# A change to a kernel

A Trainium2 kernel in Tile. Each change is traced through the code before it is run; then its result is given, and at the end why.

## The inputs

From the reference program:

~~~python
D_MODEL = 1024
BATCH = 1
SEQ = 512
DEPTH = 1
EPS = 1e-6
D_FF = 2816
FFN_RES_WEIGHT = 0.5
CONV_DIM = D_MODEL
CONV_K = 3
GLA_HEADS = 4
GLA_DK = D_MODEL // 2 // GLA_HEADS
GLA_DV = D_MODEL // GLA_HEADS
GLA_QK = GLA_HEADS * GLA_DK
GLA_V = GLA_HEADS * GLA_DV
GATE_RANK = 16
GATE_TAU = 16.0
CHUNK = 64
IN_SIZES = (CONV_DIM, CONV_DIM, CONV_DIM, GLA_QK, GLA_QK, GLA_V, GATE_RANK, GLA_V, D_MODEL, D_MODEL)
IN_COLS = sum(IN_SIZES)
SPLIT_POINTS = tuple(int(s) for s in np.cumsum(IN_SIZES)[:-1])
kernel_name = 'hybrid_conv_gla_macaron_block'
_drawn_inputs = setup_inputs
def setup_inputs(seed: int = 0) -> dict:
    key = jax.random.key(seed)
    ks = jax.random.split(key, 20)
    f32 = jnp.float32
    def nrm(k, shape, fan_in):
        return jax.random.normal(k, shape, f32) * (fan_in ** -0.5)
    def gain(k, shape):
        return 1.0 + 0.02 * jax.random.normal(k, shape, f32)
    L = DEPTH
    return {
        'x': jax.random.normal(ks[0], (BATCH, SEQ, D_MODEL), f32),
        'norm_ffn1_g': gain(ks[1], (L, D_MODEL)),
        'ffn1_w_gu': nrm(ks[2], (L, D_MODEL, 2 * D_FF), D_MODEL),
        'ffn1_w_down': nrm(ks[3], (L, D_FF, D_MODEL), D_FF),
        'norm_mix_g': gain(ks[4], (L, D_MODEL)),
        'w_in': nrm(ks[5], (L, D_MODEL, IN_COLS), D_MODEL),
        'conv_w': nrm(ks[6], (L, CONV_K, CONV_DIM), CONV_K),
        'gate_w_up': nrm(ks[7], (L, GATE_RANK, GLA_QK), GATE_RANK),
        'gate_b': 0.1 * jax.random.normal(ks[8], (L, GLA_QK), f32),
        'gla_norm_g': gain(ks[9], (L, GLA_V)),
        'w_out_conv': nrm(ks[10], (L, CONV_DIM, D_MODEL), CONV_DIM),
        'w_out_gla': nrm(ks[11], (L, GLA_V, D_MODEL), GLA_V),
        'w_o': nrm(ks[12], (L, D_MODEL, D_MODEL), D_MODEL),
        'norm_ffn2_g': gain(ks[13], (L, D_MODEL)),
        'ffn2_w_gu': nrm(ks[14], (L, D_MODEL, 2 * D_FF), D_MODEL),
        'ffn2_w_down': nrm(ks[15], (L, D_FF, D_MODEL), D_FF),
        'final_norm_g': gain(ks[16], (D_MODEL,)),
    }
def setup_inputs(seed=0):
    import zlib
    import numpy as np
    out = dict(_drawn_inputs(seed))
    spreads = {}
    factors = {'norm_ffn1_g': 4.843,
     'norm_mix_g': 2.903,
     'gate_b': 4.974,
     'gla_norm_g': 101.154,
     'norm_ffn2_g': 36.029,
     'final_norm_g': 23.427}
    for name, (base, spread) in spreads.items():
        noise = np.random.default_rng([zlib.crc32(name.encode()), seed]).standard_normal(out[name].shape)
        drawn = base * np.exp(spread * noise) if base else spread * noise
        out[name] = __import__('jax').numpy.asarray(drawn.astype(out[name].dtype))
    for name, factor in factors.items():
        out[name] = (out[name] * factor).astype(out[name].dtype)
    return out
~~~

## The kernel

This version passes the check below. Parts that the changes do not touch are left out, as marked.

~~~python
from contextlib import ExitStack
import concourse.bass as bass
import concourse.tile as tile
from concourse import mybir
from concourse.masks import make_identity
from concourse._compat import with_exitstack
F32 = mybir.dt.float32
F32R = mybir.dt.float32r
I32 = mybir.dt.int32
AF = mybir.ActivationFunctionType
ALU = mybir.AluOpType
ENG = mybir.EngineType
P = 128
S = 512
D = 1024
KD = D // P
DFF = 2816
KF = DFF // P
# ... lines 19 to 24 left out
NTB = S // P
EPS = 1e-6
TAU = 16.0
CB, CC, CU, QO, KO, VO = 0, 1024, 2048, 3072, 3584, 4096
# ... lines 29 to 34 left out
def k_parts(kt):
    return [(k0, min(8, kt - k0)) for k0 in range(0, kt, 8)]
def single(mat, kt, col):
    return [(mat, k0, nk, (col,), P) for k0, nk in k_parts(kt)]
def group(mat, kt, cols, slow=False):
    parts = [(0, 1), (1, 1)] if slow else [(0, 2)]
    parts += [(k0, 2) for k0 in range(2, kt, 2)]
    return [(mat, k0, nk, tuple(cols), P) for k0, nk in parts]
def full(mat, kt):
    return [(mat, k, 1, (0,), 1024) for k in range(kt)]
def unit_cols(u):
    return u[2] * len(u[3]) * u[4]
HW = 256
def order(firsts):
    seq = []
    n = len(firsts)
    for i, s in enumerate(firsts):
        if i == 0:
            seq += [(s, "m1"), (s, "p2")]
        seq += [(s, "q6"), (s, "p5"), (s, "q7")]
        if i + 1 < n:
            t = firsts[i + 1]
            seq += [(t, "m1"), (s, "p4")]
            seq += [(t, "p2"), (s, "p3")] if i + 2 < n else [(s, "p3")]
        else:
            seq += [(s, "p2"), (s, "p4"), (s, "p3")]
    return seq
PLAIN1, PLAIN2 = 4, 4
PLAN = []
STEPS = []
ENDS = []
def units(us):
    for u in us:
        STEPS.append((len(PLAN), None))
        PLAN.append(u)
def sets(mat, pairs):
    firsts = []
    for cols in pairs:
        firsts.append(len(PLAN))
        PLAN.extend((mat, 4 * j, 4, (c,), HW) for c in cols for j in range(2))
    STEPS.extend(order(firsts))
# ... lines 76 to 81 stand in the diff
        subs = []
        for u in range(2):
            subs.append(len(PLAN))
            PLAN.extend((mat, 8 * w + 4 * j + 2 * u, 2, (col + 512 * c,), 512)
                        for c in range(2) for j in range(2))
        for p in SEQ:
            STEPS.extend((n, p) for n in subs)
def ffn_plan(up, down, plain, slow):
    units(group(up, KD, (0, DFF, P, DFF + P), slow))
    for f in range(2, plain):
        units(single(up, KD, f * P))
        units(single(up, KD, DFF + f * P))
    sets(up, [(s * HW, DFF + s * HW) for s in range(plain // 2, KF // 2)])
    wide_sets(down, WIDE)
    units(full(down, KF)[8 * WIDE :])
    ENDS.append(len(STEPS))
def mixer_plan():
    units(group("w_in", KD, (QO, KO, QO + P, KO + P)))
    for h in (2, 3):
        units(single("w_in", KD, QO + h * P))
        units(single("w_in", KD, KO + h * P))
    wide_sets("w_in", 1, VO)
    base = {"ga": GA, "gb": GB, "cb": CB, "r": RO}
    sets("w_in", [(CC + i * HW, CU + i * HW) if n == "conv" else
                  (base[n] + 2 * i * HW, base[n] + (2 * i + 1) * HW) for n, i in MSETS])
    for d in range(KD):
        units(single("w_out_conv", KD, d * P))
    sets("w_out_gla", [(4 * i * P, (4 * i + 2) * P) for i in range(2)])
# ... lines 110 to 112 left out
    ENDS.append(len(STEPS))
# ... lines 114 to 119 left out
def block_kernel(ctx: ExitStack, tc: tile.TileContext, xT, vecs, gf, gup, wgl, wts, out):
# ... lines 121 to 125 left out
    cnt = [0]
    pools = {}
    def phase(odd, **bufs):
        stack = ExitStack()
        for n, b in bufs.items():
            pools[n] = stack.enter_context(
                tc.tile_pool(name=n if n != "small" else odd, bufs=b, reuse_waits="tile"))
        return stack
    def tile_of(pool, shape, dtype=F32):
        cnt[0] += 1
        return pools[pool].tile(shape, dtype, tag=pool, name=f"{pool}{cnt[0]}")
    def T(dtype=F32):
        return tile_of("tp", [P, S], dtype)
    def MM():
        cnt[0] += 1
        return ps.tile([P, S], F32, tag="mm", name=f"mm{cnt[0]}")
    def AUX():
        cnt[0] += 1
        return pa.tile([P, S], F32, tag="aux", name=f"aux{cnt[0]}")
    ones = front.tile([P, P], F32, tag="ones", name="ones")
    fill = front.tile([P, 24], F32, tag="fill", name="fill")
    nc.gpsimd.memset(fill, 0.0)
    nc.gpsimd.memset(ones, 1.0)
    warm = AUX()
    for i in range(WARM):
        nc.tensor.matmul(warm[:, :P], ones, ones, start=True, stop=True)
    warm_act = front.tile([P, 1], F32, tag="warm_act", name="warm_act")
    nc.scalar.activation(warm_act, ones[:, 0:1], AF.Silu)
    vec = front.tile([P, NVEC], F32, tag="vec", name="vec")
    nc.scalar.dma_start(vec, vecs)
    dram = ctx.enter_context(tc.tile_pool(name="dram", bufs=1, space=bass.MemoryType.DRAM))
    def big(name):
        return keep.tile([P, KD, S], F32, tag="X", name=name)
    XS = [big("X")]
    x = [XS[0][:, k] for k in range(KD)]
    for n, b in (("wh", 3), ("wl", 3), ("op", 14)):
        pools[n] = ctx.enter_context(tc.tile_pool(name=n, bufs=b))
    acc_row = ctx.enter_context(tc.tile_pool(name="acc_row", bufs=1))
    class Weights:
        def __init__(self, ahead):
            self.ahead = ahead
            self.issued = 0
            self.taken = 0
            self.end = 0
            self.ready = []
# ... lines 171 to 178 stand in the diff
                if p == "m1":
                    after = STEPS[i - 1][1] is not None and PLAN[STEPS[i - 1][0]][4] > HW
                    wait = PLAN[n][4] == HW and after
                    self.loads.setdefault(max(lo, i - (8 if wait else first)), []).append(n)
                    first = 6
                    self.sums.setdefault(max(lo + 3, i - 3), []).append(n)
            self.fetch(lo)
        def fetch(self, at):
# ... lines 187 to 213 stand in the diff
                raw = self.raw[n]
            else:
                a11, a12, a21, a22, s3 = self.raw[n]
                raw = {"m1": a11, "p2": a12, "q6": a11, "p5": a21, "q7": s3, "p4": a22,
                       "p3": a12}[p]
            late = at >= len(STEPS) - TAIL or ENDS[0] - TAIL <= at < ENDS[0] - 2
            h = tile_of("op" if late else "wh", [P, 1024], F32R)
            l = tile_of("op" if late else "wl", [P, 1024], F32R)
            self.cast = nc.scalar.copy(h[:, :w], raw[:, :w]).ins
# ... lines 223 to 229 stand in the diff
            self.ready.append((h, l))
        def take(self, unit=None):
            n, p = STEPS[self.taken]
            assert unit is None or PLAN[n] == unit, (PLAN[n], unit)
            while self.issued < self.end and self.issued <= self.taken + self.ahead:
                self.issue()
            self.taken += 1
            return self.ready.pop(0)
    W = Weights(2)
    ident = front.tile([P, P], F32, tag="ident", name="ident")
# ... lines 240 to 257 stand in the diff
        n = len(cols)
        for u in group(mat, kt, cols, slow):
            h, l = W.take(u)
            for i in range(u[2]):
                k = u[1] + i
                for j, (w, a) in enumerate(((h, ah), (h, al), (l, ah))):
                    for c in range(n):
                        s = (i * n + c) * P
                        nc.tensor.matmul(o[c], w[:, s : s + P], a[k], start=k == 0 and j == 0,
                                         stop=k == kt - 1 and j == 2)
                if extra is not None:
                    extra(k)
        return o
    def split(v):
        h = T(F32R)
        l = T(F32R)
        nc.scalar.copy(h, v)
        nc.vector.tensor_tensor(out=l, in0=v, in1=h.bitcast(F32), op=ALU.subtract)
        return h, l
    def halves(dtype):
        t = tile_of("op", [P, 1024], dtype)
        return t[:, :S], t[:, S:]
    class Norm:
        def __init__(self, goff):
            self.goff = goff
            self.h, self.l = [], []
        def add(self, k, sooner=False):
            xh, xl = self.h, self.l
            if k == 0:
                self.acc = acc_row.tile([P, S], F32, tag="acc", name=f"acc{self.goff}")
            if k % 2 == 0:
                xh.extend(halves(F32R))
                xl.extend(halves(F32R))
            g = vec[:, self.goff + k : self.goff + k + 1]
            if sooner and k == 0:
                nc.vector.tensor_scalar(out=xh[k], in0=x[k], scalar1=g, scalar2=None,
                                        op0=ALU.mult)
            else:
                nc.scalar.activation(xh[k], x[k], AF.Copy, scale=g)
            nc.vector.scalar_tensor_tensor(
                out=xl[k], in0=x[k], scalar=g, in1=xh[k].bitcast(F32),
                op0=ALU.mult, op1=ALU.subtract,
            )
            if k == 0:
                nc.scalar.activation(self.acc, x[k], AF.Square)
            else:
                sq = T()
                nc.scalar.activation(sq, x[k], AF.Square)
                nc.vector.tensor_tensor(out=self.acc, in0=self.acc, in1=sq, op=ALU.add)
        def finish(self):
            return rstd_rows([self.acc], D)[0]
    def rstd_rows(accs, width):
        n = len(accs)
        cnt[0] += 1
        i = cnt[0]
        def small(tag):
            t = front.tile([P, HEADS * 16], F32, tag=tag, name=f"{tag}{i}")
            return t[:, : 16 * n]
        v, s, r, q = small("st_v"), small("st_s"), small("st_r"), small("st_q")
        for a, acc in enumerate(accs):
# ... lines 318 to 332 left out
                t.rearrange("p (b c) -> p b c", c=32),
                r[:, 16 * a : 16 * (a + 1)].unsqueeze(2).to_broadcast([P, 16, 32]))
            row = acc_row.tile([P, S], F32, tag="row", name=f"row{i}") if n == 1 else T()
            nc.vector.transpose(row, t)
            rows.append(row)
        return rows
    def newton_rsqrt(r, v, s, q):
        nc.scalar.activation(s, v, AF.Sqrt)
        nc.vector.reciprocal(s, s)
        nc.vector.tensor_tensor(out=q, in0=s, in1=s, op=ALU.mult)
        nc.vector.tensor_tensor(out=q, in0=q, in1=v, op=ALU.mult)
        nc.vector.tensor_scalar(out=q, in0=q, scalar1=-0.5, scalar2=1.5,
                                op0=ALU.mult, op1=ALU.add)
        nc.vector.tensor_tensor(out=r, in0=s, in1=q, op=ALU.mult)
    def mul(out_, a, b, eng=None):
        (eng or nc.vector).tensor_tensor(out=out_, in0=a, in1=b, op=ALU.mult)
    class Set:
        def __init__(self, group_, done):
            self.group = group_
            self.done = done
            self.bank = {}
            self.v = {}
        def run(self, p):
            b = {"m1": "b", "p2": "a", "q6": "b", "p5": "c", "q7": "b", "p4": "b", "p3": "c"}[p]
            fresh = b not in self.bank
            if fresh:
                self.bank[b] = MM()
# ... lines 360 to 371 stand in the diff
            if p == "m1" and self.forked:
                self.bank["a"] = MM()
                nc.scalar.copy(self.bank["a"], o)
            elif p in ("m1", "q6", "q7"):
                v = T()
                nc.scalar.copy(v, o)
                self.v[p] = v
            self.done(self, p)
        def first(self):
            if self.forked:
                return self.bank["a"]
            t = T()
            nc.vector.tensor_tensor(out=t, in0=self.bank["a"], in1=self.v["m1"], op=ALU.add)
            return t
    class Operands:
        ORDER = ("m1", "p2", "p5", "q6", "q7", "p4", "p3")
        def __init__(self, b):
            self.b = b
            self.parts = {}
            self.sums = set()
        def sum(self, p):
            b = self.b
            v = b(*{"m1": (0, 0), "p2": (1, 0), "p5": (0, 0), "q6": (0, 0), "q7": (0, 1),
                    "p4": (1, 0), "p3": (1, 1)}[p])
            if p not in self.sums:
                self.sums.add(p)
                if p == "p5":
# ... lines 399 to 402 left out
                if p == "q7":
                    nc.vector.tensor_tensor(out=v, in0=b(1, 1), in1=v, op=ALU.subtract)
                if p == "p4":
# ... lines 406 to 408 left out
        def make(self, p):
            if p in self.parts:
                return
            i = self.ORDER.index(p)
# ... lines 413 to 415 left out
            h, l = (tile_of("op", [P, 1024], F32R) for _ in range(2))
            hv, lv = (t.rearrange("p (k t) -> p k t", t=HW) for t in (h, l))
# ... lines 418 to 422 left out
    class DownOperands:
# ... lines 424 to 432 left out
        def make(self, p):
            if p in self.parts:
                return
            b = self.b
            if p == "q6":
                self.minus(b(1, 1), b(0, 1))
            if p == "q7":
                self.minus(b(0, 1), b(0, 0))
            if p == "p4":
                self.minus(b(0, 1), b(1, 0))
            v = b(*{"m1": (0, 0), "p5": (0, 1), "q6": (0, 1), "p2": (1, 0), "q7": (0, 0),
                    "p3": (1, 1), "p4": (1, 0)}[p])
            h, l = (tile_of("op", [P, 1024], F32R) for _ in range(2))
            hv, lv = (t.rearrange("p (k t) -> p k t", t=HW) for t in (h, l))
            nc.scalar.copy(hv, v)
            nc.vector.tensor_tensor(out=lv, in0=v, in1=hv.bitcast(F32), op=ALU.subtract)
            self.parts[p] = (h, l)
        def get(self, p):
            return self.parts[p]
    def natural_set(ops, banks, done, ahead=1):
        used = {"a"}
        for at, p in enumerate(SEQ):
            for q in SEQ[at : at + ahead + 1]:
                ops.make(q)
            n = {"m1": "b", "p2": "a", "q6": "b", "p5": "c", "q7": "b", "p4": "b", "p3": "c"}[p]
            fresh = n not in used
            used.add(n)
            o = banks[n]
# ... lines 461 to 477 stand in the diff
        seq = []
        while STEPS[at + len(seq)][1] is not None and PLAN[STEPS[at + len(seq)][0]][4] == HW:
            seq.append(STEPS[at + len(seq)])
        sets = {n: None for n, _ in seq}
        number = {n: i for i, n in enumerate(sets)}
        for n, i in number.items():
            sets[n] = make(i)
            sets[n].forked = i > 0
        for i, (n, p) in enumerate(seq):
            for n_, p_ in seq[i : i + ahead + 1]:
                sets[n_].group.make(p_)
            sets[n].run(p)
            for f in hooks.get((number[n], p), ()):
                f()
    def ffn(up, down, norm, nxt, plain, at):
        xh, xl = norm.h, norm.l
        rows = []
        def finish(k):
            if k == at:
                rows.append(norm.finish())
        o = mm_group(up, KD, (0, DFF, P, DFF + P), xh, xl, extra=finish, slow=nxt is not None)
        row = rows[0]
        xn, xn_tile = {}, []
        def normed(j, l):
            if (j, l) not in xn:
                t = slice(l * HW, (l + 1) * HW)
                if not xn:
                    xn_tile.append(tile_of("hidw", [P, 4, 4, HW]))
# ... lines 506 to 515 left out
        hid = []
        wides = []
        def new_hid():
            i = len(hid)
            if i < 4 * WIDE:
                if i % 4 == 0:
                    wides.append(tile_of("hidw", [P, 8, S]))
                hid.append(wides[-1][:, 2 * (i % 4) : 2 * (i % 4) + 2])
            else:
                hid.append(tile_of("hid", [P, 2, S]))
            return hid[-1]
        def plain_pair(f, g, u):
# ... lines 528 to 533 left out
            mul(hid[-1][:, f % 2], s, t)
        xo.make("m1")
        plain_pair(0, o[0], o[1])
        xo.make("p2")
        plain_pair(1, o[2], o[3])
        for f in range(2, plain):
            g = mm_single(up, KD, f * P, xh, xl)
            u = mm_single(up, KD, DFF + f * P, xh, xl)
            if f == 2:
                xo.make("p5")
# ... lines 544 to 547 left out
        def down_operands(w):
            return DownOperands(
                lambda j, l: wides[w][:, 4 * j : 4 * j + 4, l * HW : (l + 1) * HW])
        def up_set(i):
            h = new_hid()
            def done(s, p):
                bank, v = s.bank, s.v
                if p == "p2":
                    s.g1 = T()
                    nc.scalar.activation(s.g1, s.first(), AF.Silu)
                if p == "q7":
                    u2 = T()
                    nc.vector.scalar_tensor_tensor(out=u2, in0=bank["c"], scalar=-1.0, in1=v["q7"],
                                                   op0=ALU.mult, op1=ALU.subtract)
                    s.u2 = u2
                if p == "p4":
                    nc.vector.scalar_tensor_tensor(
                        out=h[:, :, :HW], in0=pair(bank["b"]), scalar=-1.0, in1=pair(s.g1),
                        op0=ALU.mult, op1=ALU.mult)
                if p == "p3":
# ... lines 568 to 570 left out
                    mul(h[:, :, HW:], pair(s.u2), pair(g2))
                    if nxt is None and i < KD:
# ... lines 573 to 578 left out
        def pair(t):
            return t.rearrange("p (e t) -> p e t", t=HW)
        run_sets(up_set)
        def split_hid(k):
            h, l = (tile_of("op", [P, 2, S], F32R) for _ in range(2))
            t = hid[k // 2]
# ... lines 585 to 587 left out
        down_product(full(down, KF), split_hid, downs, nxt)
    def natural(i):
        X = XS[-1]
        o = AUX()
        for t in range(NTB):
            nc.tensor.transpose(o[:, t * P : (t + 1) * P], X[:, i, t * P : (t + 1) * P], ident)
        nc.scalar.copy(X[:, i], o)
    def down_product(us, split_hid, downs, nxt):
        X = XS[-1]
        def block(c, l):
            return X[:, 4 * c : 4 * c + 4, l * HW : (l + 1) * HW].rearrange(
# ... lines 599 to 601 left out
        S_ = {}
        def add(c, l, t, bank, scale):
            at = 2 * l + t, c
            if nxt is not None and at not in S_:
                S_[at] = T()
                nc.scalar.activation(S_[at], bank, AF.Copy, scale=2 * scale)
                return
            if nxt is not None:
                nc.vector.scalar_tensor_tensor(out=S_[at], in0=bank, scalar=2 * scale,
                                               in1=S_[at], op0=ALU.mult, op1=ALU.add)
                return
            x_ = block(c, l)[:, t]
            nc.vector.scalar_tensor_tensor(out=x_, in0=grid(bank), scalar=scale, in1=x_,
                                           op0=ALU.mult, op1=ALU.add)
        A = [MM(), MM()]
        def run_wide(w):
            banks = {"a": A, "b": [(MM, AUX)[w % 2]() for _ in range(2)], "c": [MM(), MM()]}
            def done(p, o):
                for t in range(2):
                    if p == "m1" and w == 0:
                        nc.scalar.copy(A[t], o[t])
                    elif p == "m1":
                        add(0, 0, t, o[t], 0.5)
                    elif p == "q6":
                        add(0, 1, t, o[t], 0.5)
                    elif p in ("p5", "q7"):
                        add(1, 1, t, o[t], -0.5)
                    elif p == "p4":
                        add(1, 0, t, o[t], -0.5)
                    elif p == "p3" and w < WIDE - 1:
                        add(0, 1, t, o[t], 0.5)
            natural_set(downs[w], banks, done)
            return banks["c"]
        for w in range(WIDE):
            C = run_wide(w)
        gr = []
        for e in range(0 if nxt else 2):
            g = acc_row.tile([P, S], F32, tag=("acc", "row")[e], name=f"gr{e}")
# ... lines 640 to 661 stand in the diff
            def back(i):
                o_ = MM()
                for t in range(NTB):
                    nc.tensor.transpose(o_[:, t * P : (t + 1) * P],
                                        S_[t, i // 4][:, i % 4 * P : (i % 4 + 1) * P], ident)
                nc.vector.scalar_tensor_tensor(out=x[i], in0=o_, scalar=0.5, in1=x[i],
                                               op0=ALU.mult, op1=ALU.add)
                nxt.add(i)
            for e in range(2):
                for t in range(NTB):
                    for i in range(TAIL):
                        mm(t, e, KF - TAIL + i, w[i], hl[i // 2])
                    if e == 1 and t % 2 == 0:
                        turned = halves(F32)
                    to = turned[t % 2] if e else S_[t, e]
                    nc.vector.tensor_tensor(out=to, in0=o[t][e], in1=S_[t, e], op=ALU.add)
                    S_[t, e] = to
                    if e == 1:
                        back(t)
            nxt.late = [lambda i=i: back(i) for i in range(NTB, KD)]
            return
        fin = []
        ys = [[] for _ in range(NTB)]
        def blocks(t):
            return t.rearrange("p (d i) -> p d i", i=P)
        last = NTB - 1
        def part(t, e, acc):
            for i in range(TAIL):
                mm(t, e, KF - TAIL + i, w[i], hl[i // 2])
# ... lines 691 to 710 left out
        def store(t):
# ... lines 712 to 716 left out
            (nc.scalar if t == last else nc.sync).dma_start(out[t, 1], ys[t][1])
        with tc.manual_schedule(engines={ENG.PE, ENG.DVE, ENG.Activation}):
            early = front.tile([P, 1], F32, tag="early", name="early")
            nc.scalar.activation(early, hl[-1][1][:, 1, 0:1].bitcast(F32), AF.Square)
            nc.scalar.activation(early, early, AF.Sqrt)
            for t in range(NTB):
# ... lines 723 to 732 left out
            store(last)
    def mixer(norm, nxt):
        xh, xl = norm.h, norm.l
        cpool = pools["small"]
        xs = dram.tile([KD, P, S], F32, tag="xs", name="xs")
        gates_d = {n: dram.tile([KD, P, S], F32, tag=n, name=n) for n in ("ga", "gb")}
        for k in range(NTB):
            nc.gpsimd.dma_start(xs[k], x[k])
        Y = [tile_of("y", [P, 2, S + 2]) for _ in range(4)]
# ... lines 742 to 745 left out
        QK = [two(0), two(1)] + [tile_of("qk", [P, 2, S]) for _ in range(2)]
        V0 = [two(2), two(3)]
        vt = [[V0[t // 2][:, t % 2] for t in range(NTB)],
              [tile_of("v", [P, S]) for _ in range(NTB)]]
        def G_tile(i, dtype=F32):
            cnt[0] += 1
            return pools["g"].tile([P, S], dtype, tag=f"g{i}", name=f"g{i}_{cnt[0]}")
        sc = pools["g"].tile([P, S], F32, tag="sc", name="sc")
        reset = pools["g"].tile([P, S], F32, tag="reset", name="reset")
        gup_w = pools["g"].tile([P, S], F32R, tag="gup_w", name="gup_w")
        glr = pools["g"].tile([P, S], F32R, tag="glr", name="glr")
# ... lines 757 to 788 left out
        def gate_k(k):
            if k < NTB:
                norm.late[k]()
                nc.gpsimd.dma_start(xs[NTB + k], x[NTB + k])
# ... lines 793 to 797 left out
        qk = mm_group("w_in", KD, (QO, KO, QO + P, KO + P), xh, xl, extra=gate_k)
# ... lines 799 to 809 left out
        for h in range(2):
            evac_q(h, qk[2 * h])
            evac_k(h, qk[2 * h + 1])
        X = XS[-1]
        done_k = set()
        def normed(j, l):
# ... lines 816 to 821 left out
            return X[:, 4 * j : 4 * j + 4, l * HW : (l + 1) * HW]
# ... lines 823 to 832 left out
        d2s = cpool.tile([P, NTB], F32, tag="d2", name="d2")
# ... lines 834 to 861 left out
        def bc(t):
            return t.unsqueeze(2).to_broadcast([P, NTB, CH])
# ... lines 864 to 875 left out
        def scores(h):
            q_, k_ = QK[h][:, 0], QK[h][:, 1]
            st = AUX()
            for t in range(NTB):
                b = slice(t * P, (t + 1) * P)
# ... lines 881 to 883 left out
            nc.vector.copy_predicated(
                sc.rearrange("p (b i) -> p b i", i=P),
                mask.unsqueeze(1).to_broadcast([P, NTB, P]),
                st.rearrange("p (b i) -> p b i", i=P),
            )
            n = NTB - 1
            tr = AUX()
            for t in range(n):
                b = slice(t * P, (t + 1) * P)
                nc.tensor.transpose(tr[:, b], KS[:, b], ident)
            nc.scalar.copy(E[:, : n * P], tr[:, : n * P])
        def state(h):
            v = vt[h // 2]
            for t in range(NTB - 1):
                if t % 2 == 0:
                    kv = AUX()
                hc = slice((t % 2) * DV, (t % 2) * DV + DV)
# ... lines 901 to 909 left out
        def output(h):
            v = vt[h // 2]
            for e in range(2):
                o = AUX()
                vc = (h % 2) * DV + e * P
                for t in range(NTB):
                    b = slice(t * P, (t + 1) * P)
# ... lines 917 to 936 left out
        def v_done(p, o):
            for t in range(2):
                if p == "m1":
                    nc.scalar.copy(A[t], o[t])
                elif p == "p2":
                    nc.scalar.copy(vt[0][t], o[t])
                elif p == "p5":
# ... lines 944 to 946 left out
                elif p == "q7":
# ... lines 948 to 950 left out
                elif p == "p3":
# ... lines 952 to 955 left out
            if p == "m1":
                scores(0)
        steps = [lambda: gates(0), decays, lambda: scale(0)]
        for h in range(2, HEADS):
            for c, evac in ((QO, evac_q), (KO, evac_k)):
# ... lines 961 to 963 left out
                if c == QO:
                    xo.make("p2" if h == 3 else "m1")
                elif h == 2:
                    xo.sum("p5")
# ... lines 968 to 976 left out
        chain = [(0, "q6", state, 0), (0, "q7", output, 0), (0, "p3", squares, 0),
                 (1, "q6", gates, 1), (1, "q7", None, 1), (1, "p4", scale, 1),
                 (2, "q6", scores, 1), (2, "q7", state, 1), (2, "p4", output, 1),
                 (3, "q6", squares, 1), (3, "q7", gates, 2), (3, "p3", None, 2),
                 (4, "q6", scale, 2), (4, "p3", scores, 2), (5, "q6", state, 2),
                 (5, "p4", output, 2), (5, "p3", squares, 2), (6, "q6", gates, 3),
                 (6, "q7", None, 3), (6, "p4", scale, 3), (7, "q6", scores, 3),
                 (7, "q7", state, 3), (7, "p4", output, 3), (8, "q6", squares, 3)]
        for n, p, f, h in chain:
            hooks[n, p] = [(lambda f=f, h=h: f(h)) if f else decays]
        hooks[2, "p3"] = [pads]
        def pair(t):
            return t.rearrange("p (e t) -> p e t", t=HW)
        def half(l):
            return slice(l * HW, (l + 1) * HW)
# ... lines 992 to 1007 left out
        def conv_done(i):
            def done(s, p):
                bank, v = s.bank, s.v
                u = Y[i][:, :, 2:]
                if p == "p2":
                    s.t1 = s.first()
# ... lines 1014 to 1016 left out
                if p == "q7":
                    s.u2 = T()
                    nc.vector.scalar_tensor_tensor(out=s.u2, in0=bank["c"], scalar=-1.0,
                                                   in1=v["q7"], op0=ALU.mult, op1=ALU.subtract)
                if p == "p4":
# ... lines 1022 to 1024 left out
                if p == "p3":
# ... lines 1026 to 1030 left out
        def cb_done(i):
            def done(s, p):
                bank, v = s.bank, s.v
                y = [Y[2 * i + a][:, :, 2:] for a in range(2)]
                if p == "p4":
# ... lines 1036 to 1040 left out
                if t is not None:
                    c = y[p == "q7"][:, :, half(p != "p2")]
                    mul(c, pair(t), c)
            return done
        def quarter(s, p):
            bank, v = s.bank, s.v
            if p not in ("p2", "q7", "p3"):
                return None
            if p == "p2":
                return s.first()
            t = T()
            if p == "q7":
                nc.vector.scalar_tensor_tensor(out=t, in0=bank["c"], scalar=-1.0, in1=v["q7"],
# ... lines 1054 to 1057 left out
        def act_done(func, use):
            def done(s, p):
                if p == "p4":
                    t = T()
                    nc.scalar.activation(t, s.bank["b"], func or AF.Copy, scale=-1.0)
                else:
                    t = quarter(s, p)
                    if t is None:
                        return
                    if p == "p2" and s.forked:
# ... lines 1068 to 1070 left out
                    elif func is not None:
                        nc.scalar.activation(t, t, func)
                use(int(p in ("p4", "q7")), int(p in ("q7", "p3")), t)
# ... lines 1074 to 1089 left out
        def make(n):
            name, i = MSETS[n]
            f = kinds[name](i)
            def done(s, p):
                if p in ("p2", "p5", "q7", "p4", "p3"):
# ... lines 1095 to 1099 left out
        def split_pair(v):
            h, l = (tile_of("op", [P, 2, S], F32R) for _ in range(2))
# ... lines 1102 to 1104 left out
        def parts(v):
            r = [hl for i in v for hl in split_pair(i)]
            return [a for a, _ in r], [b for _, b in r]
        def gate(name, d, l=None, t=None):
            t = T() if t is None else t
            if l is None:
# ... lines 1111 to 1115 left out
        def sigmoid(t):
            with tc.issue_after(W.cast):
# ... lines 1118 to 1126 left out
        AT = {3: "m1", 4: "p2", 6: "p5"}
        gb = {}
        ga = [gate("ga", d) for d in range(2)]
        x_old = [QK[2 + i][:, j] for i in range(2) for j in range(2)] + [
            pools["g"].tile([P, S], F32, tag=t, name=f"{t}_x") for t in ("sc", "reset", "gup_w", "glr")]
# ... lines 1132 to 1162 left out
        def gla_done(i):
            def done(s, p):
                if not (i == 1 and p in ("q6", "p5", "q7")):
                    finish_late()
                if p not in ("p2", "q7", "p4", "p3"):
                    return
                a, l = int(p in ("p4", "q7")), int(p in ("q7", "p3"))
                d = 4 * i + 2 * a
                g = gb[i, a, l]
                if p == "p4":
                    nc.vector.scalar_tensor_tensor(out=g, in0=s.bank["b"], scalar=-1.0, in1=g,
                                                   op0=ALU.mult, op1=ALU.mult)
                else:
                    mul(g, quarter(s, p), g)
                y = two(d // 2)
                nc.vector.tensor_tensor(out=y[:, :, half(l)], in0=y[:, :, half(l)], in1=pair(g),
                                        op=ALU.add)
                if p in ("p4", "p3"):
                    def f():
                        for j, (b, c) in enumerate(split_pair(y)):
                            m_h[d + j], m_l[d + j] = b, c
                    late.append(f)
            return done
        def reload():
            XS.append(big("X2"))
            x[:] = [XS[-1][:, k] for k in range(KD)]
        run_sets(lambda i: Set(oo, gla_done(i)), hooks={(0, "p3"): [reload]})
        finish_late()
        def evac(d, o):
            nc.vector.tensor_tensor(out=x[d], in0=o, in1=x_old[d], op=ALU.add)
            nxt.add(d)
        for d, o in enumerate(mm_group("w_o", KD, (0, P, 2 * P, 3 * P), m_h, m_l)):
            evac(d, o)
        for d in range(4, KD - 2):
# ... lines 1197 to 1203 stand in the diff
        for k in range(KD):
            nc.sync.dma_start(x[k], xT[k])
            if k < 2 or k == 3:
                W.issue()
        W.early = 5
        for k in range(KD):
# ... lines 1210 to 1216 stand in the diff
    with phase("small3", **FFN):
        W.phase(5)
        ffn("ffn2_w_gu", "ffn2_w_down", n2, None, PLAIN2, 5)
def kernel(**inputs):
    import numpy as _np
    import concourse.bacc as _bacc
    import concourse.tile as _tile
    from concourse import mybir as _mybir
    from concourse.bass_utils import run_bass_kernel_spmd as _run
    def cols(a):
        a = _np.asarray(a).reshape(-1, P)
        return a.T
    def block(u):
        mat, k0, nk, cs, w = u
        a = mats[mat]
        b = _np.stack([a[k0 * P : (k0 + nk) * P, c : c + w].reshape(nk, P, w) for c in cs], axis=1)
        return b.transpose(2, 0, 1, 3).reshape(-1)
    i = {n: _np.asarray(a) for n, a in inputs.items()}
    mats = {n: i[n][0] for n in ("ffn1_w_gu", "ffn1_w_down", "w_in", "w_out_conv", "w_out_gla",
                                 "w_o", "ffn2_w_gu", "ffn2_w_down")}
    arrays = {
        "xT": _np.ascontiguousarray(i["x"][0].T.reshape(KD, P, S)),
        "vecs": _np.ascontiguousarray(_np.concatenate(
            [cols(i[n]) for n in ("norm_ffn1_g", "norm_mix_g", "norm_ffn2_g",
                                  "gla_norm_g", "conv_w", "gate_b")], axis=1)),
        "gf": _np.ascontiguousarray(i["final_norm_g"].reshape(1, D)),
        "gup": _np.ascontiguousarray(i["gate_w_up"][0]),
# ... lines 1244 to 1250 left out
    args.append(nc.dram_tensor("y", (NTB, 2, P, 512), _mybir.dt.float32, kind="ExternalOutput").ap())
# ... lines 1252 to 1256 left out
~~~

## The check

Each version is built for the chip and then run in the instruction-level simulator with its race detector on. The run must end, and the outputs must be finite and agree with the reference within bounds. A version can fail by a data race, a semaphore race, a deadlock, NaN or inf, wrong values, a read of memory that it has not written, or a refusal by the build. The simulator fills memory that was never written with NaN and refuses most reads of bytes that still belong to an earlier tile. Tile gives a tile its slot at its first write; tiles of one tag take their slots in the order in which the code first writes them, while other ready work may be reordered; a deadlock over slots is found when the kernel is built. The race detector takes semaphore waits and drains, with what follows from them, as order. Queue order serves between TensorE's matmuls and transposes, except in the row-tile case below; on another engine it does not order a compute instruction's write after an earlier compute instruction's read, whatever the distance. It also counts as data races, when nothing orders them, two engines on one PSUM bank and 32-partition quadrant, reads included; two matmuls from different row tiles of one tiling mode into one bank and quadrant; and two Pool instructions in which different Q7 cores both read or both write the same 16 partitions, the cores being counted from each operand's start partition. A wait on an engine's compute instruction covers its earlier compute instructions. Most reads of SBUF or PSUM bytes last written under another tensor's name are refused, padding included.

## Change 1, to the kernel above

~~~diff
--- before.py
+++ after.py
@@ -76,6 +76,7 @@
 MSETS = [("ga", 0), ("gb", 0), ("ga", 1), ("conv", 0), ("gb", 1), ("conv", 1), ("conv", 2),
          ("conv", 3), ("cb", 0), ("cb", 1), ("r", 0), ("r", 1)]
 WIDE = 2
+SLOTS = 10
 SEQ = ("m1", "p5", "q6", "p2", "q7", "p3", "p4")
 def wide_sets(mat, n=1, col=0):
     for w in range(n):
@@ -171,8 +172,10 @@
             self.raw = {}
             self.loads = {}
             self.sums = {}
+            self.first = {}
         def phase(self, early, first=6):
             self.early = early
+            self.until = [-1] * SLOTS
             lo, self.end = self.end, [e for e in ENDS if e > self.end][0]
             for i in range(lo, self.end):
                 n, p = STEPS[i]
@@ -187,27 +190,44 @@
             inside = at < self.end and STEPS[at][1] is not None
             for n, p in STEPS[at : min(at + (3 if inside else self.early), self.end)]:
                 if p is None and n not in self.raw:
-                    self.raw[n] = self.dma(n)
+                    self.raw[n] = self.dma(n, STEPS.index((n, None)))
                 elif p is not None and not inside:
                     break
-        def dma(self, n):
+        def slot(self, until):
+            i = min(range(SLOTS), key=lambda j: self.until[j])
+            self.until[i] = until
+            cnt[0] += 1
+            return pools["f"].tile([P, 1024], F32, tag=f"f{i}", name=f"f{cnt[0]}")
+        def dma(self, n, until):
             u = PLAN[n]
             w = unit_cols(u)
             o = offset(n)
-            t = tile_of("f", [P, 1024])
+            t = self.slot(until)
             nc.sync.dma_start(t[:, :w], wts[o : o + P * w].rearrange("(p n) -> p n", p=P))
             return t
-        def add(self, out_, a):
-            nc.gpsimd.dma_start(out_, a, accum_op=ALU.add)
+        def load_set(self, n):
+            a = {p: STEPS.index((n, p)) for p in SEQ}
+            for i in range(self.issued, a["m1"]):
+                if STEPS[i][1] is None and STEPS[i][0] not in self.raw:
+                    self.raw[STEPS[i][0]] = self.dma(STEPS[i][0], i)
+            a21 = self.dma(n + 2, max(a["p5"], a["m1"] + 3))
+            a11 = self.dma(n, a["p2"] + 3)
+            a22 = self.dma(n + 3, a["p4"])
+            s3 = self.slot(a["q7"])
+            a12 = self.dma(n + 1, a["p3"])
+            self.raw[n] = [a11, a12, a21, a22, s3]
+        def add(self, out_, a, after=None):
+            with ExitStack() if after is None else tc.issue_after(after):
+                return nc.gpsimd.dma_start(out_, a, accum_op=ALU.add).ins
         def issue(self):
             at = self.issued
             self.fetch(at)
             for n in self.loads.get(at, ()):
-                self.raw[n] = [self.dma(n + i) for i in range(4)] + [tile_of("f", [P, 1024])]
+                self.load_set(n)
             for n in self.sums.get(at, ()):
                 a11, a12, a21, a22, s3 = self.raw[n]
                 nc.vector.tensor_tensor(out=s3, in0=a11, in1=a21, op=ALU.add)
-                self.add(a21, a22)
+                self.first[n] = self.add(a21, a22)
             n, p = STEPS[at]
             w = unit_cols(PLAN[n])
             if p is None:
@@ -223,7 +243,8 @@
             nc.vector.tensor_tensor(out=l[:, :w], in0=raw[:, :w], in1=h[:, :w].bitcast(F32),
                                     op=ALU.subtract)
             if p == "m1":
-                self.add(a11, a21)
+                twin = n + 4 if STEPS[at + 1] == (n + 4, "m1") else n
+                self.add(a11, a21, self.first[twin])
             if p == "p2":
                 self.add(a12, a11)
             self.issued += 1
@@ -240,18 +261,15 @@
     make_identity(nc, ident)
     ones_r = front.tile([P, P], F32R, tag="ones_r", name="ones_r")
     nc.gpsimd.tensor_copy(ones_r, ones)
-    def mm3(o, wh, wl, ah, al, first, last):
-        nc.tensor.matmul(o, wh, ah, start=first, stop=False)
-        nc.tensor.matmul(o, wh, al, start=False, stop=False)
-        nc.tensor.matmul(o, wl, ah, start=False, stop=last)
     def mm_single(mat, kt, col, ah, al):
         o = MM()
         for u in single(mat, kt, col):
             h, l = W.take(u)
-            for i in range(u[2]):
-                k = u[1] + i
-                mm3(o, h[:, i * P : (i + 1) * P], l[:, i * P : (i + 1) * P],
-                    ah[k], al[k], k == 0, k == kt - 1)
+            for j, (w, a) in enumerate(((h, ah), (h, al), (l, ah))):
+                for i in range(u[2]):
+                    k = u[1] + i
+                    nc.tensor.matmul(o, w[:, i * P : (i + 1) * P], a[k], start=j == k == 0,
+                                     stop=j == 2 and k == kt - 1)
         return o
     def mm_group(mat, kt, cols, ah, al, extra=None, slow=False):
         o = [MM() for _ in cols]
@@ -360,12 +378,12 @@
             o = self.bank[b]
             bh, bl = self.group.get(p)
             h, l = W.take()
-            for k in range(4):
-                for e in range(2):
-                    s = slice(k * HW + e * P, k * HW + (e + 1) * P)
-                    t = slice(k * HW, (k + 1) * HW)
-                    to = o[:, e * HW : (e + 1) * HW]
-                    for j, (ww, aa) in enumerate(((h, bh), (h, bl), (l, bh))):
+            for j, (ww, aa) in enumerate(((h, bh), (h, bl), (l, bh))):
+                for k in range(4):
+                    for e in range(2):
+                        s = slice(k * HW + e * P, k * HW + (e + 1) * P)
+                        t = slice(k * HW, (k + 1) * HW)
+                        to = o[:, e * HW : (e + 1) * HW]
                         nc.tensor.matmul(to, ww[:, s], aa[:, t],
                                          start=fresh and k == 0 and e == 0 and j == 0,
                                          stop=k == 3 and j == 2, skip_group_check=True)
@@ -461,17 +479,14 @@
             bh, bl = ops.get(p)
             for u in range(2):
                 h, l = W.take()
-                for i in range(2):
-                    k = 2 * u + i
-                    wh, wl = (a[:, i * 512 : (i + 1) * 512] for a in (h, l))
-                    for t in range(2):
-                        s = slice(k * HW + t * P, k * HW + (t + 1) * P)
-                        nc.tensor.matmul(o[t], bh[:, s], wh, start=fresh and k == 0,
-                                         stop=False, skip_group_check=True)
-                        nc.tensor.matmul(o[t], bh[:, s], wl, start=False, stop=False,
-                                         skip_group_check=True)
-                        nc.tensor.matmul(o[t], bl[:, s], wh, start=False, stop=k == 3,
-                                         skip_group_check=True)
+                for j, (ww, aa) in enumerate(((h, bh), (h, bl), (l, bh))):
+                    for i in range(2):
+                        k = 2 * u + i
+                        for t in range(2):
+                            s = slice(k * HW + t * P, k * HW + (t + 1) * P)
+                            nc.tensor.matmul(o[t], aa[:, s], ww[:, i * 512 : (i + 1) * 512],
+                                             start=fresh and j == k == 0,
+                                             stop=j == 2 and k == 3, skip_group_check=True)
             done(p, o)
     def run_sets(make, ahead=2, hooks={}):
         at = W.taken
@@ -640,22 +655,22 @@
             nc.sync.dma_start(g, gf[:, 512 * e : 512 * (e + 1)].to_broadcast([P, 512]))
             gr.append(g)
         o = [[A[0], MM()], [A[1], MM()], [C[0], AUX()], [C[1], AUX()]]
-        def mm(t, e, k, w, hl):
+        def mm(t, e, k, w, hl, js=range(3)):
             wh, wl = (a[:, 512 * e : 512 * (e + 1)] for a in w)
             a, b = (v[:, k % 2, t * P : (t + 1) * P] for v in hl)
-            nc.tensor.matmul(o[t][e], a, wh, start=k == K0 and e == 1, stop=False,
-                             skip_group_check=True)
-            nc.tensor.matmul(o[t][e], a, wl, start=False, stop=False, skip_group_check=True)
-            nc.tensor.matmul(o[t][e], b, wh, start=False, stop=k == KF - 1,
-                             skip_group_check=True)
+            for j in js:
+                nc.tensor.matmul(o[t][e], b if j == 1 else a, wl if j == 2 else wh,
+                                 start=k == K0 and e == 1 and j == 0,
+                                 stop=k == KF - 1 and j == 2, skip_group_check=True)
         K0 = 8 * WIDE
         for k in range(K0, KF - TAIL):
             if k % 2 == 0:
                 hl = split_hid(k)
             w = W.take(us[k])
-            for t in range(NTB):
-                for e in range(2):
-                    mm(t, e, k, w, hl)
+            for j in range(3):
+                for t in range(NTB):
+                    for e in range(2):
+                        mm(t, e, k, w, hl, (j,))
         w = [W.take(u) for u in us[KF - TAIL :]]
         hl = [split_hid(k) for k in range(KF - TAIL, KF, 2)]
         if nxt is not None:
@@ -1197,7 +1212,7 @@
             evac(d, mm_single("w_o", KD, d * P, m_h, m_l))
         for d, o in [(d, mm_single("w_o", KD, d * P, m_h, m_l)) for d in range(KD - 2, KD)]:
             evac(d, o)
-    FFN = dict(f=10, hidw=2, hid=3, tp=9)
+    FFN = dict(f=1, hidw=2, hid=3, tp=9)
     with phase("small1", **FFN):
         W.phase(1)
         n1 = Norm(V_G1)
@@ -1210,7 +1225,7 @@
             n1.add(k, sooner=True)
         nm = Norm(V_GM)
         ffn("ffn1_w_gu", "ffn1_w_down", n1, nm, PLAIN1, 5)
-    with phase("small2", f=10, tp=6, v=4, qk=2, g=1, y=4, small=1):
+    with phase("small2", f=1, tp=6, v=4, qk=2, g=1, y=4, small=1):
         W.phase(4, 5)
         n2 = Norm(V_G2)
         mixer(nm, n2)
~~~

### Trace

1. Hunks in order.
 - `SLOTS = 10`: a constant.
 - `phase`: `self.first = {}` and `self.until = [-1] * SLOTS`.
 - `fetch`, `slot`, `dma`, `load_set`: raw weight tiles move from tag `f` (10 buffers) to tags `f0`..`f9` (1 buffer each). A set loads as a21, a11, a22, s3, a12.
 - `add`: takes an optional `after` and returns the instruction. `first[n]` keeps the `a21 += a22` DMA.
 - `issue`, `m1`: the `a11 += a21` DMA is put behind `first[twin]`.
 - `mm_single`, `Set.run`, `natural_set`, `mm`: the three products become an outer loop. `mm3` goes.
 - `f=10` becomes `f=1` in all phases.

2. Space: ten tags of [P,1024] fp32 at 4096 B give 40960 B, equal to ten buffers of one tag. Whether a left-out line still calls `tile_of("f", ...)` or `mm3` cannot be seen. Every printed user is converted.

3. Is each `until` at or after the real last access?
 - a11 is read by the casts m1 and q6 and by the DMA at p2. In a plain set 0 with m1 at b, q6 is b+2 and `p2 + 3` is b+4. In set 1, m1 = b+5, p2 = b+7, q6 = b+9, until = b+10. In a wide set, q6 precedes p2.
 - a21 is read by the m1 DMA and p5, and `max(a["p5"], a["m1"] + 3)` covers both.
 - a22 ends at p4, s3 at q7, a12 at p3.
 All are covered. Besides, the real release follows all accessors, so `until` only picks the tag.

4. Phase 1, first trips. `slow` gives 5 group units plus 4 singles, so b = 9.
 - Steps 0..2 take f0..f2. `issue(3)` fetches 3..7 into f3..f7.
 - `load_set` first loads unit 8 into f8, through `range(self.issued, a["m1"])`.
 - Then a21 takes f9, a11 f0, a22 f1, s3 f2 and a12 f3 (until 3). f3 is freed by the cast that `issue(3)` emits next, and that cast's data was loaded earlier on the queue.
 - Set 1 loads at 8 into f4..f8 (untils 4..8). The last is released by the cast of step 8, and its sums come at 11. No circle.

5. Steady trip, m1(k) = c, load at c-6. Set k-2 holds untils c-9, c-9, c-8, c-6, c-4; set k-1 holds c-2, c-2, c-1, c+1, c+3. `min` picks set k-2's five. The new a12 waits for the cast at c-4, and sums come at c-3. s3's first write at c-3 follows the cast at c-6.

6. Last plain set into the wide set, the tightest place. With last m1 = c, its untils are a21 c+4, s3 c+5, a22 c+7, a12 c+8, a11 c+9, and W = c+9.
 - u0 loads at c+3 into the previous set's slots (c-2, c-2, c-1, c+1, c+2), all past.
 - u1 loads at c+4: a21←c+4, a11←c+5, a22←c+7, s3←c+8, a12←c+9.
 - Sums of u1 are in `issue(c+7)`, before the casts of c+7 and c+8 that free two of those slots. Does this deadlock?
 - The cast at c+7 reads only the old a22. The cast at c+8 reads the old a12 after the `a12 += a11` DMA emitted at c+6. Neither reads anything of u1, and their `wh`/`wl` buffers come free from matmuls of older steps.
 - Here tag order binds only tiles of one tag, so the casts may go ahead of the s3 write on VectorE. The graph has no cycle. The old slot of a11 is really free after the c+6 DMA.

7. Second wide set, V = W+14.
 - u0 loads at W+8 into slots W+3, W+4, W+8, W+9, W+9. Its sums at W+11 are later.
 - u1 loads at W+9: a21 and a11←W+10, a22←W+11, s3←W+12, a12←W+13. Sums at W+12 put the s3 write before the cast of W+12 in code. That cast reads only the old a22 of W, so again it is ready by itself.
 - The final units take slots until V+3, V+4 at V+12, V+13, all past.

8. Mixer, M = lo, early 4, W = M+8. Both wide loads fall at M+3.
 - Units M..M+7 sit in f0..f7. u0 takes f8, f9, f0, f1, f2; u1 takes f3..f7 (untils M+3..M+7).
 - u1's DMAs wait for casts M+3..M+5 and M+7, whose data were all queued earlier, and s3 waits for cast M+6. No unit load stands behind a waiting DMA.
 - The plain set after it loads at b-8 = W+6 into W+3, W+4, W+8, W+9, W+9, with sums at W+11. Set 1 loads at W+13 into W+10, W+10, W+11, W+12, W+13.
 - `w_out_gla`: six live units at Z+2 leave four free slots, and the fifth is Z+2's own. The next set takes Z+3..Z+7.
 - Phase 3 mirrors phase 1 with b = F+8.

9. `self.first[twin]`: could the key be missing or the edge close a loop? In a wide set at W, the next step is (n+4, "m1"), and sums of n+4 ran at W-2. Elsewhere `twin = n`, summed three steps earlier. `first[u1]` waits for the s3 write (WAR on a21), hence for the cast at c+8, W'+12 or M+6, with W' the first wide set's start. All precede the m1 whose add is held. No loop. The edge adds no synchronisation; the data waits on a21 and a11 are still tracked. The argument is an instruction, as with `W.cast`.

10. Accumulation.
 - `Set.run`: the only start is j=0, k=0, e=0. The Trainium skill's PSUM page says it clears the bits of the whole bank, so e=1's first product overwrites and later ones add. Both j=1 and j=2 come after.
 - `natural_set`: `j == k == 0` gives one start per `o[t]`. The products are bh·wh, bl·wh, bh·wl, the old three.
 - `mm`: j=0 a·wh, j=1 b·wh, j=2 a·wl. The start at K0 is for e=1 only, j=0 first. Banks with e=0 continue as before.
 - `mm_single`: one start, one stop. Its units have 8 parts, so no second unit intervenes.
 Only rounding order changes, in fp32 sums.

11. Stale names: each `slot` tile is written by a DMA or, for s3, by the `tensor_tensor` at sums, before q7's cast. No second tile of that tag is asked for in between, since its `until` is q7.

12. Weighing: the riskiest new access is u1's s3 write, in a slot whose old reader is emitted one step later. It closes because the cast of a12 or a22 needs nothing of u1. What remains open is left-out users of `mm3` or tag `f`. The forecast is that the version passes.

Verdict before the run: it passes the check (chance of passing: 85 in 100).

### Result

The version passed the check. It also gave the right result on a Trainium2 chip.

## Why change 1 passed

A near version deadlocked:

~~~text
DeadlockException: Deadlock detected!
Tile f551_3662 (needed by I-3663, InstDMACopy from kernel.py::206) is waiting for a slot of tag 'f7' of pool 'f' (bufs=1); all of that tag's slots are held by f533_3586.
Tile f609_4040 (needed by I-4041, InstDMACopy from kernel.py::206) is waiting for a slot of tag 'f8' of pool 'f' (bufs=1); all of that tag's slots are held by f534_3588.
Tile f607_4037 (needed by I-4038, InstDMACopy from kernel.py::206) is waiting for a slot of tag 'f0' of pool 'f' (bufs=1); all of that tag's slots are held by f536_3592.
[cut]
~~~

From that version to this one (the hunks that bear on the fault; 5 others are left out):

~~~diff
--- before.py
+++ after.py
@@ -208,4 +208,7 @@
         def load_set(self, n):
             a = {p: STEPS.index((n, p)) for p in SEQ}
+            for i in range(self.issued, a["m1"]):
+                if STEPS[i][1] is None and STEPS[i][0] not in self.raw:
+                    self.raw[STEPS[i][0]] = self.dma(STEPS[i][0], i)
             a21 = self.dma(n + 2, max(a["p5"], a["m1"] + 3))
             a11 = self.dma(n, a["p2"] + 3)
~~~

The weak place is the mixer start. `W.phase(4, 5)` puts both wide loads at M+3 (M the phase's first step), with wide steps from M+8. `fetch` has then loaded only M..M+6, into f0..f6. Two sets take ten tiles, so every tag would hold a set tile before unit M+7 asks for one. The `for i in range(self.issued, a["m1"])` loop loads M+7 into f7 first. The sets then take f8, f9, f0..f7, and each waits only for casts up to M+7.

The near version lacks this loop. Its a21, a11, a22 and s3 of the first wide unit go to f7, f8, f9 and f0. The message shows f7, f8 and f0 held by f533, f534 and f536, which matches that order. At M+4, M+7 picks the smallest `until`, a21's M+11, which is f7. No other tile asks for f7 between the two sets and the next set's load, so the waiting f551 is unit M+7's tile. a21 is released only after its p5 cast at M+10. That cast's `wh` and `wl` tiles come after M+7's in tag order, and M+7's cast needs f551: a circle. The rule is the stated one: a slot comes at first write, in code order within a tag, with one slot per tag here. The five other differing hunks are not printed, but every wait shown in the message is for a slot of pool `f`, and the printed loop changes which tile holds f7.

The trace in hindsight. The forecast was right. Step 8 decided it: with M+7 in f7, "No unit load stands behind a waiting DMA" holds. It did not name the preload line there; step 4 did. Step 12 put the main risk on u1's s3 write instead. Step 1 misplaces one line: `self.first = {}` stands beside `self.sums = {}`, before `phase`, and only `self.until` is set in `phase`. Step 11 is false: "No second tile of that tag is asked for in between". In step 6's own case the old s3 has `until` c+5, yet u1's a11 asks for that tag at c+4, before the q7 cast at c+5. The slot's release, after all accessors, protects the bytes. The other counts hold on recount, including untils W+3, W+4, W+8, W+9, W+9. The pass settles step 2's doubt about left-out users of `mm3` or tag `f`, and step 6's ordering question.

To carry over. When a shared pool becomes one-buffer tags chosen by predicted last use, check at each bulk load that every earlier-needed tile not yet requested gets its tag first. Count this at each phase start, where the prefetch window ends short of the first set.
